# A change to a kernel

A Trainium2 kernel in raw Bass. Each change is traced through the code before it is run; then its result is given, and at the end why.

## The inputs

From the reference program:

~~~python
D_MODEL = 1024
BATCH = 1
SEQ = 256
DEPTH = 2
GRID_W = 64
CHUNK = 128
EPS = 1e-6
MIX_WIDTH = D_MODEL
RET_HEADS = 8
RET_DH = (MIX_WIDTH // 2) // RET_HEADS
RET_WIDTH = RET_HEADS * RET_DH
ROPE_BASE = 10000.0
NA_HEADS = 8
NA_DH = (MIX_WIDTH // 2) // NA_HEADS
NA_WIDTH = NA_HEADS * NA_DH
NA_WIN_R = 8
NA_WIN_C = 16
NA_QBLK = 16
AB_IN_DIM = 4 * RET_WIDTH + 3 * NA_WIDTH
SSD_INNER = 2 * D_MODEL
SSD_HEADDIM = 64
SSD_HEADS = SSD_INNER // SSD_HEADDIM
SSD_GROUPS = 4
SSD_HPG = SSD_HEADS // SSD_GROUPS
SSD_STATE = 128
SSD_CONV = 5
SSD_XBC = SSD_INNER + 2 * SSD_GROUPS * SSD_STATE
SSD_IN_DIM = SSD_INNER + SSD_XBC + 2 * SSD_HEADS
FFN_DIM = 2816
FFN_CONV = 3
N_EVEN = (DEPTH + 1) // 2
N_ODD = DEPTH // 2
DEPTH_2 = 1
HEAD_DIM = 64
MOBA_HEADS = 8
NSA_HEADS = 8
NSA_GROUPS = 2
NSA_HPG = NSA_HEADS // NSA_GROUPS
N_HEADS_TOTAL = MOBA_HEADS + NSA_HEADS
MOBA_WIDTH = MOBA_HEADS * HEAD_DIM
NSA_WIDTH = NSA_HEADS * HEAD_DIM
NSA_KV_WIDTH = NSA_GROUPS * HEAD_DIM
def setup_inputs(seed=0):
    out = dict(first_inputs(seed))
    for name, value in second_inputs(seed + 1).items():
        if name != "x":
            out[name + "_2"] = value
    return out
def setup_inputs(seed=0):
    import zlib
    import numpy as np
    out = dict(_drawn_inputs(seed))
    spreads = {}
    factors = {'c_conv_b': 3.436,
     'norm_w_2': 5.67,
     'q_norm_a_2': 8.0,
     'k_norm_a_2': 8.0,
     'q_norm_b_2': 8.0,
     'k_norm_cmp_2': 8.0,
     'k_norm_sel_2': 8.0,
     'k_norm_win_2': 8.0,
     'cmp_pos_k_2': 8.0,
     'cmp_w1_k_2': 4.325,
     'cmp_w2_k_2': 4.534,
     'cmp_pos_v_2': 8.0,
     'rel_bias_2': 3.754}
    for name, (base, spread) in spreads.items():
        noise = np.random.default_rng([zlib.crc32(name.encode()), seed]).standard_normal(out[name].shape)
        drawn = base * np.exp(spread * noise) if base else spread * noise
        out[name] = jnp.asarray(drawn.astype(out[name].dtype))
    for name, factor in factors.items():
        out[name] = (out[name] * factor).astype(out[name].dtype)
    return out
~~~

## The kernel

This version passes the check below. Parts that the changes do not touch are left out, as marked.

~~~python
from contextlib import ExitStack
import numpy as np
import concourse.bass as bass
from concourse import mybir
ALU = mybir.AluOpType
ACT = mybir.ActivationFunctionType
F32 = mybir.dt.float32
F32R = mybir.dt.float32r
AXX = mybir.AxisListType.X
P = 128
S = 256
NT = S // P
D = 1024
KD = D // P
EPS = 1e-6
NEG = -1e30
DH = 64
NH = 8
FF = 2816
FI = FF // 256
# ... lines 21 to 25 left out
GW = 64
NRAW, NHI, NLO = 4, 3, 3
SLOT = 2048
# ... lines 29 to 37 left out
    def done(self, family, key=0, by=1):
        s = self.sem(family)
        self.count[family] += by
        assert (family, key) not in self.marks or by == 16, (family, key)
        self.marks[(family, key)] = self.count[family]
        return s, by
    def at(self, family, key=0):
        s = self.sem(family)
        if self.known is None:
            return s, max(1, self.marks.get((family, key), 1))
        return s, self.known[(family, key)]
def bc(ap, axis, n):
    a = ap.unsqueeze(axis)
    shape = list(a.shape)
    shape[axis] = n
    return a.to_broadcast(shape)
def shape_constants():
    i = np.arange(P)
    ident = np.eye(P)
# ... lines 57 to 67 left out
    kc = np.arange(GW)
    c0 = np.clip(qc - 8, 0, GW - 16)[:, None]
    nm = np.where((kc[None] >= c0) & (kc[None] < c0 + 16), 0.0, NEG)
# ... lines 71 to 77 left out
    at, n = {}, 0
    for name, a in parts:
        at[name] = (n, n + a.shape[1])
        n += a.shape[1]
    table = np.concatenate([a.astype(np.float32) for _, a in parts], 1)
    pfb = np.concatenate([pf, pb], 1).astype(np.float32)
# ... lines 84 to 89 left out
    negs = np.tile(np.where(dd >= 0, 0.0, NEG)[None, :], (16, 1)).astype(np.float32)
    return at, table, pfb, onehot, negs
CONST_AT, CONST_TABLE, CONST_PFB, CONST_ONEHOT, CONST_NEGS = shape_constants()
NCONST = CONST_TABLE.shape[1]
# ... lines 94 to 101 stand in the diff
    rows.append(("ssdn", r(I["c_norm_g"][0])))
# ... lines 103 to 112 left out
def build(nc, I, out, known):
    ctx = ExitStack()
    with ctx:
        C = Counts(nc, ctx, known)
        done, at = C.done, C.at
        def sb(name, shape, dt=F32):
            return ctx.enter_context(nc.sbuf_tensor(name, shape, dt))
        PS = ctx.enter_context(nc.psum_tensor("PS", [P, 8, 512], F32))
        x = sb("x", [P, NT, D])
        hn = sb("hn", [P, NT, D])
# ... lines 123 to 126 left out
        raw = [sb(f"raw{i}", [P, SLOT]) for i in range(NRAW)]
        whi = [sb(f"whi{i}", [P, SLOT], F32R) for i in range(NHI)]
        wlo = [sb(f"wlo{i}", [P, SLOT], F32R) for i in range(NLO)]
        gpost = sb("gpost", [P, D])
        cst = sb("cst", [P, NCONST])
        rows = vector_rows(I)
        col_at, n = {}, 0
        for name, ap in rows:
# ... lines 135 to 137 left out
            col_at[name] = n
# ... lines 139 to 148 stand in the diff
        ident = cc("ident")
        def col(name, j=0):
            c = col_at[name] + j
            return cols[:, c:c + 1]
        slots, slot_no = [], {}
        def add(name, parts, width):
# ... lines 155 to 203 left out
        for n, nm in enumerate(("kc", "vc")):
# ... lines 205 to 211 left out
        for nm in ("k", "v"):
# ... lines 213 to 215 left out
        for n in range(2):
            tm(("GA", n), w2, GM + 512 * n)
            tm(("GB", n), w2, GM + D + 512 * n)
            wide((("YA", n), 0), I["w_branch_a_2"][0], 0, 512 * n, 4, 512)
# ... lines 220 to 225 stand in the diff
            if len(shape) == 2:
                v = v.rearrange("p (a b) -> p a b", a=shape[0])
            elif len(shape) == 3:
                v = v.rearrange("p (a b c) -> p a b c", a=shape[0], b=shape[1])
            return v
# ... lines 231 to 234 left out
        pfb = view(10240, 2, 512)
# ... lines 236 to 239 left out
        brow = A[:, 14516:14532]
        zt = [view(1024 * i, NT, 512) for i in range(2)]
        xs = [view(2048 + 1024 * i, NT, 512) for i in range(2)]
# ... lines 243 to 248 left out
        cvb = view(10496, 6, S)
# ... lines 250 to 256 stand in the diff
        vsw = view(7168, NT, 2, P)
# ... lines 258 to 265 left out
        kcm = view(13696, 2, P)
# ... lines 267 to 287 stand in the diff
        toe = nc.dram_tensor("t5_rows", [16, P, 384], F32, kind="Internal").ap()
        narep = nc.dram_tensor("na_rows", [NH, GW, 465], F32, kind="Internal").ap()
# ... lines 290 to 299 stand in the diff
                        .then_inc(*done(f"w_raw{n % NRAW}", n, 16))
            sp.wait_ge(*at("x", (5, NT - 1)))
            sp.dma_start(out[0].rearrange("(t p) d -> p t d", p=P), x[:, :, :]).then_inc(*done("stored", 0, 16))
            sp.wait_ge(*at("stored", 0))
# ... lines 304 to 309 stand in the diff
                nc.gpsimd.tensor_tensor(wlo[n % NLO][:, 0:width], raw[n % NRAW][:, 0:width],
                                        whi[n % NHI][:, 0:width].bitcast(F32), ALU.subtract)\
                    .then_inc(*done("w_lo", n))
        @block.tensor
        def _(pe):
            mm = nc.tensor.matmul
            def three(o, wh, wl, ah, al, first, last, moving_w):
                if moving_w:
                    mm(o, ah, wh, start=first, stop=False)
                    mm(o, ah, wl, start=False, stop=False)
                    return mm(o, al, wh, start=False, stop=last)
# ... lines 321 to 359 stand in the diff
            def to_T(name, src, nk, b0):
                for k in range(nk):
                    for t in range(NT):
                        i = tr(PS[:, b0 + k // 2, (k % 2) * S + t * P:(k % 2) * S + (t + 1) * P],
                               src[:, t, k * P:(k + 1) * P], ident)
                    i.then_inc(*done("turned", (name, k)))
# ... lines 366 to 374 stand in the diff
                for i in range(FI + 1):
# ... lines 376 to 402 stand in the diff
            pe.wait_ge(*read(("rk", 1)))
            slot_fm(("nq", 0), 2)
            slot_fm(("nq", 1), 3)
            pe.wait_ge(*at("rT", ("rq", 1)))
            pe.wait_ge(*at("rT", ("rk", 1)))
# ... lines 408 to 480 left out
            pe.wait_ge(*read(("nv", 1)))
            pe.wait_ge(*read(("nk", 1)))
            pe.wait_ge(*at("gn_c", 1))
            attention("na", [operands(h, nqT, nkT, h // 2, lambda c, h=h: nv[:, c, h * DH:(h + 1) * DH], False)
                             for h in range(NH)], lambda i: None)
# ... lines 486 to 498 stand in the diff
            i.then_inc(*done("cums"))
# ... lines 500 to 512 stand in the diff
                    slot_fm((("bc", g), 0), 0)
            def ssd(g):
# ... lines 515 to 518 left out
                else:
                    pe.wait_ge(*at("T_lo", (("y", g - 1), 3)))
# ... lines 521 to 568 left out
                if g == SG - 1:
# ... lines 570 to 576 stand in the diff
            out_proj("mo1", 8, lambda k: (8 + k) % 16)
# ... lines 578 to 584 stand in the diff
                if a >= 2:
                    pe.wait_ge(*at("hT", (a - 2, 1)))
                to_T(nm, hn[:, :, 512 * (a % 2):512 * (a % 2) + 512], 4, 4 + 2 * (a % 2))
            pe.wait_ge(*read(("qa", 1)))
# ... lines 589 to 598 left out
            pe.wait_ge(*read(("vc", 0)))
            slot_tm(("gb", 0), 0, 0, True, True, 24, 8)
            head_T("ksv", 3)
            pe.wait_ge(*read(("gb", 1)))
# ... lines 603 to 605 left out
            for a, nm in enumerate("kv"):
# ... lines 607 to 613 stand in the diff
                            c, kk = k * 256 + m * P, 8 * j + k
# ... lines 615 to 618 left out
                    i.then_inc(*done("w_used", n))
# ... lines 620 to 648 left out
            def g_blocks(n):
                for a, nm in enumerate(("GA", "GB")):
                    if n == 0:
                        pe.wait_ge(*read((("za", "zb")[a], 1)))
                    else:
                        pe.wait_ge(*read(((nm, n - 1), 1)))
                    block_tm((nm, n), 2 * a)
# ... lines 656 to 662 stand in the diff
                               for h in range(NH)], lambda i: None)
# ... lines 664 to 670 left out
            pe.wait_ge(*at("T_lo", ("y2", KD - 1)))
            y_blocks(0)
            g_blocks(1)
# ... lines 674 to 681 stand in the diff
            def high(upto):
                while nxt[0] <= min(upto, NS - 1):
                    n = nxt[0]
                    parts, width = slots[n]
                    act.wait_ge(*at(f"w_raw{n % NRAW}", n))
                    if n >= NHI:
                        act.wait_ge(*at("w_used", n - NHI))
                    act.activation(whi[n % NHI][:, 0:width], raw[n % NRAW][:, 0:width], ACT.Copy)\
                        .then_inc(*done("w_hi", n))
                    nxt[0] += 1
            def used(name):
                n = slot_no[name]
                high(n + 2)
                act.wait_ge(*at("w_used", n))
                high(n + 3)
            def sqrt_of(key, o, i, width):
                act.activation(o, i, ACT.Sqrt, scale=1.0 / width, bias=eps[0:o.shape[0], 0:1]).then_inc(*done("root", key))
            def T_hi(name, nk, kt0, b0, gains):
                for k in range(nk):
                    if k % 2 == 0:
                        act.wait_ge(*at("turned", (name, k + 1)))
                    src = PS[:, b0 + k // 2, (k % 2) * S:(k % 2 + 1) * S]
                    g = gains(k)
# ... lines 705 to 721 stand in the diff
            def ffn(l):
                for i in range(FI + 1):
                    if i < FI:
                        for q in range(4):
# ... lines 726 to 730 left out
                            act.activation(fac[i % 2][:, q, :],
                                           PS[:, 2 * (i % 2) + q // 2, (q % 2) * S:(q % 2 + 1) * S], ACT.Identity,
                                           scale=col(f"fw{l}1", j), bias=col(f"fb{l}", j)).then_inc(*done("f_ctr", (l, i, q)))
# ... lines 734 to 736 left out
                        if i >= 2:
                            act.wait_ge(*at("w_used", slot_no[("D", l, i - 2)]))
# ... lines 739 to 768 stand in the diff
                act.activation(spx[:, 1, 0:n], spx[:, 0, 0:n], ACT.Abs).then_inc(*done("sp_abs", key))
                act.wait_ge(*at("sp_abs", key))
                act.activation(spx[:, 2, 0:n], spx[:, 1, 0:n], ACT.Exp, scale=-1.0).then_inc(*done("sp_exp", key))
# ... lines 772 to 779 stand in the diff
                        i = act.activation(dst[:, t, :], PS[:, b0 + t, :], func, scale=scale)
# ... lines 781 to 840 left out
                        e.then_inc(*done("a_pt", (tag, j)))
# ... lines 842 to 852 stand in the diff
                act.dma_start(dtt[:, 4 + r, 0:w], I[nm].rearrange("a b c -> a (b c)").to_broadcast([P, w]))\
                    .then_inc(*done("load_ssd", 0, 16))
            act.dma_start(dtt[:, 6, 0:32], I["c_d_skip"].to_broadcast([P, 32])).then_inc(*done("load_ssd", 0, 16))
# ... lines 856 to 907 left out
            for j in range(5):
# ... lines 909 to 919 stand in the diff
                    src = bass.AP(toe.tensor, (NH * k + h) * P * 384 + 127, [[383, P], [1, S]])
# ... lines 921 to 948 left out
            head_norm("qb", 2)
# ... lines 950 to 956 stand in the diff
            used(("gb", 0))
# ... lines 958 to 977 left out
            act.activation(cpt[:, :, :], PS[:, 5, 0:S].rearrange("p (a b) -> p a b", a=2), ACT.Copy).then_inc(*done("c_pte"))
# ... lines 979 to 983 left out
            def g_evac(n):
# ... lines 985 to 991 stand in the diff
            high(slot_no[(("YB", 0), 0)] + 2)
# ... lines 993 to 997 left out
        def _(dve):
            tt, ts, stt3 = nc.vector.tensor_tensor, nc.vector.tensor_scalar, nc.vector.scalar_tensor_tensor
            lk = lambda ins: link(dve, "dve", ins)
            def T_lo(name, nk, kt0, b0, gains):
                for k in range(nk):
                    if k % 2 == 0:
                        dve.wait_ge(*at("T_hi", (name, k + 1)))
                    src = PS[:, b0 + k // 2, (k % 2) * S:(k % 2 + 1) * S]
                    g = gains(k)
                    stt3(out=Tl[:, kt0 + k, :], in0=src, scalar=1.0 if g is None else g,
                         in1=Th[:, kt0 + k, :].bitcast(F32), op0=ALU.mult, op1=ALU.subtract)\
# ... lines 1009 to 1035 stand in the diff
                return stt3(out=dst[:, a:a + n], in0=src[:, b:b + n], scalar=ws, in1=dst[:, a:a + n], op0=ALU.mult, op1=ALU.add)
            def ffn(l):
                for i in range(FI):
# ... lines 1039 to 1053 left out
                    tt(fpr[p][:, :, :], fac[p][:, 0:2, :], fac[p][:, 2:4, :], ALU.mult).then_inc(*done("f_prod", (l, i)))
                    dve.wait_ge(*at("f_ahi", (l, i)))
# ... lines 1056 to 1061 stand in the diff
                ts(w(3), w(2), 1.0, None, ALU.add).then_inc(*done("sp_u", key))
# ... lines 1063 to 1068 left out
                lk(tt(w(7), w(7), w(4), ALU.mult))
# ... lines 1070 to 1088 stand in the diff
            softplus("ret", 16, lg)
            lk(ts(lg, lg, -1.0, None, ALU.mult))
            def rope(nm, a, b0):
                dve.wait_ge(*at("w_used", slot_no[(nm, 1)]))
                for t in range(NT):
# ... lines 1094 to 1098 left out
                    for hf in range(2):
                        sn = bc(cc("sin")[:, DH * t + 32 * hf:DH * t + 32 * hf + 32], 1, NH)
                        i = tt(h3(tmp)[:, :, 32 * hf:32 * hf + 32], h3(src)[:, :, 32 * (1 - hf):32 * (1 - hf) + 32], sn, ALU.mult)
                    i.then_inc(*done("read_v", (nm, t)))
                    dve.wait_ge(*read((nm, t)))
                    tt(o, o, tmp, ALU.add).then_inc(*done("rope", (nm, t)))
            rope("rq", 0, 0)
            rope("rk", 1, 2)
            dve.wait_ge(*at("load_pfb"))
            def decay(h):
# ... lines 1109 to 1149 left out
            def attention(tag, n, bias, causal, write):
# ... lines 1151 to 1156 left out
                for i in range(n + 2):
                    if i < n:
# ... lines 1159 to 1161 left out
                        for t in range(NT):
                            nk = P if causal and t == 0 else S
                            o = nc.vector.tensor_tensor_reduce(
                                out=sc[i % 2][:, t, 0:nk], in0=PS[:, 4 + i % 2, t * S:t * S + nk], in1=bias(i, t),
                                scale=1.0, scalar=-3e38, op0=ALU.add, op1=ALU.max,
                                accum_out=st[:, 64 + 2 * (i % 4) + t:65 + 2 * (i % 4) + t])
# ... lines 1168 to 1173 left out
            def na_write(j, rc, o):
# ... lines 1175 to 1184 stand in the diff
            for t in range(NT):
# ... lines 1186 to 1192 stand in the diff
                .then_inc(*done("la"))
            dve.wait_ge(*at("la"))
            def ssd_conv(g, j):
# ... lines 1196 to 1198 left out
                for k in (0, 1, 3, 4):
                    for m in range(2):
                        i = taps(cvb[:, 2 * j + m, :], PS[:, b, m * S:(m + 1) * S], col(f"cw{k}", ch(m)), k - 2)
# ... lines 1202 to 1209 stand in the diff
                c, r, hf = u // 4, (u // 2) % 2, u % 2
# ... lines 1211 to 1215 left out
            def ssd(g):
# ... lines 1217 to 1270 left out
                dve.wait_ge(*at("root", ("s", g)))
# ... lines 1272 to 1276 left out
            for j in range(3):
# ... lines 1278 to 1287 stand in the diff
                    dve.wait_ge(*at("q_sq", (nm, t)))
                    i = nc.vector.tensor_reduce(st[:, 104 + 8 * t:112 + 8 * t], h3(sqb[:, t, :]), AXX, ALU.add)
                i.then_inc(*done("q_ss", nm))
                dve.wait_ge(*at("root", ("q", nm)))
                lk(nc.vector.reciprocal(st[:, 136:152], st[:, 120:136]))
                if a >= 2:
                    dve.wait_ge(*at("turned", (("qa", "ka")[a - 2], 3)))
# ... lines 1295 to 1308 left out
            def windows(a, b):
# ... lines 1310 to 1317 left out
                i.then_inc(*done("read_v", (("kc", "vc")[a], 0)))
                dve.wait_ge(*read((("kc", "vc")[a], 0)))
            dve.wait_ge(*at("w_used", slot_no[("vc", 0)]))
# ... lines 1321 to 1327 stand in the diff
                    .then_inc(*done("x_lo", a))
# ... lines 1329 to 1388 left out
            for n in range(2):
                for a, nm in enumerate(("YA", "YB")):
                    dve.wait_ge(*read(((("GA", "GB")[a], n), 1)))
                    dve.wait_ge(*at("w_used", slot_no[((nm, n), 0)]))
# ... lines 1393 to 1405 stand in the diff
                for hf in range(2):
# ... lines 1407 to 1434 left out
~~~

## The check

Each version is built for the chip and then run in the instruction-level simulator with its race detector on. The run must end, and the outputs must be finite and agree with the reference within bounds. A version can fail by a data race, a semaphore race, a deadlock, NaN or inf, wrong values, a read of memory that it has not written, or a refusal by the build. The simulator fills memory that was never written with NaN and refuses most reads of bytes that still belong to an earlier tile.

## Change 1, to the kernel above

~~~diff
--- before.py
+++ after.py
@@ -94,8 +94,8 @@
 def vector_rows(I):
     r = lambda ap: ap.rearrange("(k p) -> k p", p=P)
     rows = []
+    rows.append(("mix1", r(I["norm_mix_pre"][1])))
     for l in range(2):
-        rows.append((f"mix{l}", r(I["norm_mix_pre"][l])))
         rows.append((f"ffn{l}", r(I["norm_ffn_pre"][l])))
     rows.append(("sec", r(I["norm_w_2"][0])))
     rows.append(("gn", r(I["ab_ret_gn_g"][0])))
@@ -139,10 +139,12 @@
             n += k
         NR = -(-(n + 1) // P)
         qn = NR * P
-        cols = sb("cols", [P, NR * P + 8])
+        cols = sb("cols", [P, NR * P + 16])
+        col_at["mix0"] = NR * P + 8
         st = sb("st", [P, 160])
         eps = sb("eps", [P, 1])
-        A = sb("arena", [P, 15000])
+        sqj = sb("sqj", [P, 512])
+        A = sb("arena", [P, 14800])
         def cc(name):
             a, b = CONST_AT[name]
             return cst[:, a:b]
@@ -220,6 +222,7 @@
             wide((("YB", n), 0), I["w_branch_b_2"][0], 0, 512 * n, 4, 512)
         dn("fo", I["w_out_2"][0], 4)
         NS = len(slots)
+        by_vector = {slot_no[("D", l, i)] for l in range(2) for i in range(FI)}
         def view(a, *shape):
             n = int(np.prod(shape))
             v = A[:, a:a + n]
@@ -250,7 +253,6 @@
         qk = view(12032, 2, NT, P)
         stt = view(12544, 2, 512)
         dtt = view(13568, 12, 64)
-        ssx = view(14336, 0 or 1, 512)
         qaT, kaT, qbT = (view(1024 * i, 4, S) for i in range(3))
         va, za, zb = (view(3072 + 1024 * i, NT, 512) for i in range(3))
         kswT = view(6144, 4, S)
@@ -267,21 +269,24 @@
         kcT = view(13952, 32)
         w2c = view(13984, 2, 2, DH)
         gb = view(14240, NT, 24)
-        cpr = view(14300, NT, P)
-        cpt = view(14560, NT, P)
+        cpr = view(14288, NT, P)
+        cpt = view(14544, NT, P)
         sg = [view(1024 * i, NT, 512) for i in range(2)]
         fac = [view(1024 * i, 4, S) for i in range(2)]
         fpr = [view(2048 + 512 * i, 2, S) for i in range(2)]
-        rowb = view(0, NR + 1, P)
-        oneh = A[0:32, 1024:1408]
-        negs = A[0:16, 1408:1792]
-        relb = A[0:32, 1792:1808]
+        rowb = view(6144, NR + 1, P)
+        rowm = A[0:8, 7040:7168]
+        oneh = A[0:32, 7168:7552]
+        negs = A[0:16, 7552:7936]
+        relb = A[0:32, 7936:7952]
         t5r = A[0:16, 13600:13984]
         chain = {}
         def link(eng, name, ins):
             chain[name] = chain.get(name, 0) + 1
             ins.then_inc(*done(name + "_chain", chain[name]))
             eng.wait_ge(*at(name + "_chain", chain[name]))
+        def low(n):
+            return at("w_lo_v" if n in by_vector else "w_lo", n)
         def read(key):
             by_scalar = known is None or ("read_a", key) in known
             return at("read_a" if by_scalar else "read_v", key)
@@ -290,10 +295,28 @@
         block = ctx.enter_context(nc.Block())
         @block.sync
         def _(sp):
-            sp.dma_start(x[:, :, :], I["x"][0].rearrange("(t p) d -> p t d", p=P)).then_inc(*done("load_x", 0, 16))
+            def set_up_loads():
+                sp.dma_start(cst[:, P:NCONST], I["const_table"][:, P:NCONST]).then_inc(*done("load_cst", 0, 16))
+                sp.wait_ge(*at("rows_clear"))
+                for name, ap in rows:
+                    c = col_at[name]
+                    sp.dma_start(rowb[c % P:c % P + ap.shape[0], c // P, :], ap).then_inc(*done("load_rows", 0, 16))
+                for j, nm in enumerate(("q_norm_a_2", "k_norm_a_2", "q_norm_b_2", "k_norm_sel_2", "k_norm_win_2", "k_norm_cmp_2")):
+                    sp.dma_start(rowb[j:j + 1, NR, :].rearrange("p (r d) -> p r d", r=2),
+                                 bc(I[nm], 1, 2)).then_inc(*done("load_rows", 0, 16))
+                sp.dma_start(oneh, I["const_onehot"]).then_inc(*done("load_t5", 0, 16))
+                sp.dma_start(negs, I["const_negs"]).then_inc(*done("load_t5", 0, 16))
+                sp.dma_start(relb, I["rel_bias_2"]).then_inc(*done("load_t5", 0, 16))
+                sp.dma_start(brow, I["ab_ret_decay_logit"].rearrange("a b c -> a (b c)").to_broadcast([P, 16]))\
+                    .then_inc(*done("load_dl", 0, 16))
+                sp.dma_start(narep, bc(I["ab_na_rpb"][0].rearrange("h a b -> h (a b)"), 1, GW)).then_inc(*done("na_rows", 0, 16))
+            for t in range(NT):
+                sp.dma_start(x[:, t, :], I["x"][0, t * P:(t + 1) * P]).then_inc(*done(f"load_x{t}", 0, 16))
             for n, (parts, width) in enumerate(slots):
+                if n == NRAW:
+                    set_up_loads()
                 if n >= NRAW:
-                    sp.wait_ge(*at("w_lo", n - NRAW))
+                    sp.wait_ge(*low(n - NRAW))
                 for (nk, nc_, a, b), src in parts:
                     dst = raw[n % NRAW][:, 0:nk * nc_].rearrange("p (k c) -> p k c", k=nk)[:, :, a:b]
                     sp.dma_start(dst, src.rearrange("(k p) c -> p k c", p=P))\
@@ -304,6 +327,8 @@
         @block.gpsimd
         def _(pool):
             for n, (parts, width) in enumerate(slots):
+                if n in by_vector:
+                    continue
                 pool.wait_ge(*at("w_hi", n))
                 if n >= NLO:
                     pool.wait_ge(*at("w_used", n - NLO))
@@ -321,39 +346,44 @@
                 mm(o, wh, ah, start=first, stop=False)
                 mm(o, wh, al, start=False, stop=False)
                 return mm(o, wl, ah, start=False, stop=last)
-            def slot_tm(name, b0, kt0, first, last, ncol=512, nk=4):
+            def slot_tm(name, b0, kt0, first, last, ncol=512, nk=4, fresh=None):
                 n = slot_no[name]
-                pe.wait_ge(*at("w_lo", n))
+                pe.wait_ge(*low(n))
                 h, l = whi[n % NHI], wlo[n % NLO]
                 for k in range(nk):
+                    if fresh:
+                        pe.wait_ge(*at("T_lo", (fresh, kt0 % KD + k)))
                     for t in range(NT):
                         i = three(PS[:, b0 + t, 0:ncol], h[:, k * ncol:(k + 1) * ncol], l[:, k * ncol:(k + 1) * ncol],
                                   Th[:, kt0 + k, t * P:(t + 1) * P], Tl[:, kt0 + k, t * P:(t + 1) * P],
                                   first and k == 0, last and k == nk - 1, True)
                 i.then_inc(*done("w_used", n))
-            def block_tm(name, b0):
-                slot_tm((name, 0), b0, 0, True, False)
-                slot_tm((name, 1), b0, 4, False, True)
-            def slot_fm(name, b):
+            def block_tm(name, b0, fresh=None):
+                slot_tm((name, 0), b0, 0, True, False, fresh=fresh)
+                slot_tm((name, 1), b0, 4, False, True, fresh=fresh)
+            def slot_fm(name, b, fresh=None):
                 n = slot_no[name]
-                pe.wait_ge(*at("w_lo", n))
+                pe.wait_ge(*low(n))
                 h, l = whi[n % NHI], wlo[n % NLO]
                 for m in range(2):
                     for k in range(KD):
+                        if fresh and m == 0:
+                            pe.wait_ge(*at("T_lo", (fresh, k)))
                         c = k * 256 + m * P
                         i = three(PS[:, b, m * S:(m + 1) * S], h[:, c:c + P], l[:, c:c + P], Th[:, k, :], Tl[:, k, :],
                                   k == 0, k == KD - 1, False)
                 i.then_inc(*done("w_used", n))
             def slot_dn(name, ah, al, first, last):
                 n = slot_no[name]
-                pe.wait_ge(*at("w_lo", n))
+                pe.wait_ge(*low(n))
                 h, l = whi[n % NHI], wlo[n % NLO]
-                for k in range(2):
-                    for t in range(NT):
-                        for hf in range(2):
-                            c = k * D + hf * 512
-                            i = three(PS[:, 4 + 2 * t + hf, :], h[:, c:c + 512], l[:, c:c + 512], ah(k, t), al(k, t),
-                                      first and k == 0, last and k == 1, True)
+                for k, t in ((0, 0), (1, 0), (0, 1), (1, 1)) if last else ((0, 0), (0, 1), (1, 0), (1, 1)):
+                    for hf in range(2):
+                        c = k * D + hf * 512
+                        i = three(PS[:, 4 + 2 * t + hf, :], h[:, c:c + 512], l[:, c:c + 512], ah(k, t), al(k, t),
+                                  first and k == 0, last and k == 1, True)
+                    if last and (k, t) == (1, 0):
+                        i.then_inc(*done("sum_0", n))
                 i.then_inc(*done("w_used", n))
             def tr(o, src, idn):
                 return nc.tensor.transpose(o, src, idn)
@@ -366,9 +396,10 @@
             def norm_T(l):
                 pe.wait_ge(*at("n_hn", (l, NT - 1)))
                 to_T(("n", l), hn, KD, 0)
-                pe.wait_ge(*at("T_lo", (("n", l), KD - 1)))
-            def out_proj(name, n, kt_of):
+            def out_proj(name, n, kt_of, fresh=None):
                 for j in range(n):
+                    if fresh:
+                        pe.wait_ge(*at("T_lo", (fresh, 2 * j + 1)))
                     slot_dn((name, j), lambda k, t: Th[:, kt_of(2 * j + k), t * P:(t + 1) * P],
                             lambda k, t: Tl[:, kt_of(2 * j + k), t * P:(t + 1) * P], j == 0, j == n - 1)
             def ffn(l):
@@ -376,27 +407,32 @@
                     if i < FI:
                         if i >= 2:
                             pe.wait_ge(*at("f_conv", (l, i - 2)))
-                        slot_fm(("G", l, i), 2 * (i % 2))
+                        slot_fm(("G", l, i), 2 * (i % 2), ("n", 2 * l + 1) if i == 0 else None)
+                        if i == 0:
+                            pe.wait_ge(*at("T_lo", (("n", 2 * l + 1), KD - 1)))
                         slot_fm(("V", l, i), 2 * (i % 2) + 1)
                     if i >= 1:
                         pe.wait_ge(*at("f_alo", (l, i - 1)))
                         p = (i - 1) % 2
                         slot_dn(("D", l, i - 1), lambda k, t: aTh[:, p, k, t * P:(t + 1) * P],
                                 lambda k, t: aTl[:, p, k, t * P:(t + 1) * P], i == 1, i == FI)
-            pe.wait_ge(*at("load_cst"))
+            pe.wait_ge(*at("load_ident"))
+            pe.wait_ge(*at("load_mix0"))
+            tr(PS[:, 7, 0:8], rowm, ident[0:8, 0:8]).then_inc(*done("mix0_T"))
+            norm_T(0)
+            block_tm("rq", 0, ("n", 0))
             pe.wait_ge(*at("load_rows"))
             for r in range(NR):
-                i = tr(PS[:, r // 4, (r % 4) * P:(r % 4 + 1) * P], rowb[:, r, :], ident)
-            i = tr(PS[:, 3, 0:8], rowb[0:8, NR, :], ident[0:8, 0:8])
+                i = tr(PS[:, 4 + r // 4, (r % 4) * P:(r % 4 + 1) * P], rowb[:, r, :], ident)
+            i = tr(PS[:, 6, 0:8], rowb[0:8, NR, :], ident[0:8, 0:8])
             pe.wait_ge(*at("load_t5"))
-            mm(PS[0:16, 2, 0:384], relb, oneh, start=True, stop=True).then_inc(*done("set_up"))
-            pe.wait_ge(*at("t5_sum"))
-            pe.wait_ge(*at("cols"))
-            norm_T(0)
-            block_tm("rq", 0)
+            pe.wait_ge(*at("mix0_col"))
+            mm(PS[0:16, 7, 0:384], relb, oneh, start=True, stop=True).then_inc(*done("set_up"))
             block_tm("rk", 2)
             pe.wait_ge(*read(("rq", 1)))
             block_tm("rv", 0)
+            pe.wait_ge(*at("cols_act"))
+            pe.wait_ge(*at("cols"))
             for a, nm in enumerate(("rq", "rk")):
                 pe.wait_ge(*at("rope", (nm, 1)))
                 to_T(nm, rqk[a], 4, 4 + 2 * a)
@@ -486,13 +522,11 @@
             pe.wait_ge(*at("y0"))
             pe.wait_ge(*at("a_o", ("na", NH - 1)))
             to_T("y0", hn, KD, 0)
-            pe.wait_ge(*at("T_lo", ("y0", KD - 1)))
-            out_proj("mo0", 4, lambda k: 8 + k)
+            out_proj("mo0", 4, lambda k: 8 + k, "y0")
             norm_T(1)
             ffn(0)
             norm_T(2)
-            pe.wait_ge(*at("T_lo", (("n", 2), KD - 1)))
-            slot_tm(("dt", 0), 0, 0, True, True, 64, 8)
+            slot_tm(("dt", 0), 0, 0, True, True, 64, 8, fresh=("n", 2))
             pe.wait_ge(*at("la"))
             for j, (m, c, dr) in enumerate((("gt", 0, 0), ("lt", 1, 1), ("le", 1, 0), ("ge", 0, 1))):
                 i = mm(PS[:, 4, 32 * j:32 * j + 32], cc(m), dtt[:, 2 + c, 32 * dr:32 * dr + 32], start=True, stop=True)
@@ -500,13 +534,13 @@
             def ssd_slot(g, j):
                 if j == 0:
                     if g >= 1:
-                        pe.wait_ge(*read((("bc", g - 1), 0)))
+                        pe.wait_ge(*at("c_cnv", (g - 1, 2)))
                     slot_tm((("z", g), 0), 0, 0, True, False)
                 elif j == 1:
                     slot_tm((("z", g), 1), 0, 4, False, True)
                 elif j in (2, 3):
                     if g >= 1:
-                        pe.wait_ge(*read((("xs", g - 1), j - 2)))
+                        pe.wait_ge(*at("c_cnv", (g - 1, j - 2)))
                     slot_fm((("xs", g), j - 2), j)
                 else:
                     pe.wait_ge(*read((("z", g), 1)))
@@ -570,7 +604,7 @@
                     pe.wait_ge(*at("T_lo", (("y", g), 3)))
             for j in range(5):
                 if j == 0:
-                    pe.wait_ge(*at("dt_in"))
+                    pe.wait_ge(*at("sp_x", "ssd"))
                 ssd_slot(0, j)
             for g in range(SG):
                 ssd(g)
@@ -578,7 +612,7 @@
             norm_T(3)
             ffn(1)
             norm_T(4)
-            block_tm("qa", 0)
+            block_tm("qa", 0, ("n", 4))
             block_tm("ka", 2)
             def head_T(nm, a):
                 pe.wait_ge(*read((nm, 1)))
@@ -607,7 +641,7 @@
                 pe.wait_ge(*at("x_lo", a))
                 for j in range(2):
                     n = slot_no[("w1" + nm, j)]
-                    pe.wait_ge(*at("w_lo", n))
+                    pe.wait_ge(*low(n))
                     h, l = whi[n % NHI], wlo[n % NLO]
                     for m in range(2):
                         for k in range(8):
@@ -656,7 +690,7 @@
             def y_blocks(n):
                 for a, nm in enumerate(("YA", "YB")):
                     if n:
-                        pe.wait_ge(*at("mrg", (n - 1, a)))
+                        pe.wait_ge(*at("mrg_p", (n - 1, a)))
                     slot_tm(((nm, n), 0), 4 + 2 * a, 8 + 4 * a, True, True)
             pe.wait_ge(*read(("va", 1)))
             attention("moba", [operands(h, qaT, kaT, h // 2, lambda c, h=h: va[:, c, h * DH:(h + 1) * DH], True)
@@ -674,8 +708,7 @@
             y_blocks(1)
             pe.wait_ge(*at("mrg", (1, 1)))
             to_T("mrg", hn, KD, 0)
-            pe.wait_ge(*at("T_lo", ("mrg", KD - 1)))
-            out_proj("fo", 4, lambda k: k)
+            out_proj("fo", 4, lambda k: k, "mrg")
         @block.scalar
         def _(act):
             nxt = [0]
@@ -705,17 +738,37 @@
                     act.activation(Th[:, kt0 + k, :], src, ACT.Identity, scale=1.0 if g is None else g)\
                         .then_inc(*done("T_hi", (name, k)))
             def norm(l, gain):
-                act.wait_ge(*at("n_ss", l))
-                sqrt_of(("n", l), st[:, 2:4], st[:, 0:2], D)
+                for t in range(NT):
+                    if l:
+                        act.wait_ge(*at("x", (l - 1, t)))
+                    else:
+                        act.wait_ge(*at("eps"))
+                        act.wait_ge(*at(f"load_x{t}"))
+                    act.activation(hn[:, t, :], x[:, t, :], ACT.Square, accum_out=st[:, t:t + 1]).then_inc(*done("n_ss", (l, t)))
+                    act.wait_ge(*at("n_ss", (l, t)))
+                    sqrt_of(("n", l, t), st[:, 2 + t:3 + t], st[:, t:t + 1], D)
+                if l == 0:
+                    act.wait_ge(*at("mix0_T"))
+                    act.activation(cols[:, col_at["mix0"]:col_at["mix0"] + 8], PS[:, 7, 0:8], ACT.Copy)\
+                        .then_inc(*done("mix0_col"))
+                    high(0)
+                    act.wait_ge(*at("mix0_col"))
                 T_hi(("n", l), KD, 0, 0, lambda k: col(gain, k))
-            def post(l, last, vec):
-                used(last)
-                for j in range(4):
-                    i = act.activation(hn[:, j // 2, (j % 2) * 512:(j % 2 + 1) * 512], PS[:, 4 + j, :], ACT.Square,
-                                       accum_out=st[:, 4 + j:5 + j])
-                i.then_inc(*done("p_ss", l))
-                act.wait_ge(*at("p_sum", l))
-                sqrt_of(("p", l), st[:, 10:12], st[:, 8:10], D)
+            def post(l, last):
+                n = slot_no[last]
+                high(n + 2)
+                act.activation(st[:, 157:158], eps[:, 0:1], ACT.Sqrt)
+                for t in range(NT):
+                    act.wait_ge(*at(("sum_0", "w_used")[t], n))
+                    for hf in range(2):
+                        b = 4 + 2 * t + hf
+                        if (t, hf) != (0, 0):
+                            act.wait_ge(*at("p_ss", (l, (0, 0, 1)[2 * t + hf - 1], (0, 1, 0)[2 * t + hf - 1])))
+                        act.activation(sqj[:, :], PS[:, b, :], ACT.Square, accum_out=st[:, b:b + 1])\
+                            .then_inc(*done("p_ss", (l, t, hf)))
+                    act.wait_ge(*at("p_sum", (l, t)))
+                    sqrt_of(("p", l, t), st[:, 10 + t:11 + t], st[:, 8 + t:9 + t], D)
+                high(n + 3)
             def load_gpost(l):
                 src = (I["norm_mix_post"], I["norm_ffn_post"])[l % 2][l // 2:l // 2 + 1, :]
                 act.dma_start(gpost[:, :], src.to_broadcast([P, D])).then_inc(*done("load_gpost", l, 16))
@@ -739,30 +792,17 @@
                         act.wait_ge(*at("f_prod", (l, i)))
                         act.activation(aTh[:, i % 2, :, :], fpr[i % 2][:, :, :], ACT.Copy).then_inc(*done("f_ahi", (l, i)))
                         high(slot_no[("V", l, i)] + 3)
-            act.wait_ge(*at("rows_clear"))
-            act.dma_start(cst[:, :], I["const_table"]).then_inc(*done("load_cst", 0, 16))
-            for name, ap in rows:
-                c = col_at[name]
-                act.dma_start(rowb[c % P:c % P + ap.shape[0], c // P, :], ap).then_inc(*done("load_rows", 0, 16))
-            for j, nm in enumerate(("q_norm_a_2", "k_norm_a_2", "q_norm_b_2", "k_norm_sel_2", "k_norm_win_2", "k_norm_cmp_2")):
-                act.dma_start(rowb[j:j + 1, NR, :].rearrange("p (r d) -> p r d", r=2),
-                              bc(I[nm], 1, 2)).then_inc(*done("load_rows", 0, 16))
-            act.dma_start(oneh, I["const_onehot"]).then_inc(*done("load_t5", 0, 16))
-            act.dma_start(negs, I["const_negs"]).then_inc(*done("load_t5", 0, 16))
-            act.dma_start(relb, I["rel_bias_2"]).then_inc(*done("load_t5", 0, 16))
-            act.dma_start(brow, I["ab_ret_decay_logit"].rearrange("a b c -> a (b c)").to_broadcast([P, 16]))\
-                .then_inc(*done("load_dl", 0, 16))
-            act.dma_start(narep, bc(I["ab_na_rpb"][0].rearrange("h a b -> h (a b)"), 1, GW)).then_inc(*done("na_rows", 0, 16))
-            load_gpost(0)
-            act.wait_ge(*at("set_up"))
-            act.wait_ge(*at("eps"))
-            for b in range((NR + 3) // 4):
-                n = min(4, NR - 4 * b) * P
-                i = act.activation(cols[:, 512 * b:512 * b + n], PS[:, b, 0:n], ACT.Copy)
-            i.then_inc(*done("cols_act"))
-            act.wait_ge(*at("t5_sum"))
-            act.dma_start(toe, bc(t5r, 1, P)).then_inc(*done("t5_out", 0, 16))
-            act.dma_start(pfb[:, :, :], I["const_pfb"].rearrange("p (a b) -> p a b", a=2)).then_inc(*done("load_pfb", 0, 16))
+            act.dma_start(cst[:, 0:P], I["const_table"][:, 0:P]).then_inc(*done("load_ident", 0, 16))
+            act.dma_start(rowm, I["norm_mix_pre"][0].rearrange("(k p) -> k p", p=P)).then_inc(*done("load_mix0", 0, 16))
+            def set_up():
+                act.wait_ge(*at("set_up"))
+                for b in range((NR + 3) // 4):
+                    n = min(4, NR - 4 * b) * P
+                    i = act.activation(cols[:, 512 * b:512 * b + n], PS[:, 4 + b, 0:n], ACT.Copy)
+                i.then_inc(*done("cols_act"))
+                act.wait_ge(*at("t5_sum"))
+                act.dma_start(toe, bc(t5r, 1, P)).then_inc(*done("t5_out", 0, 16))
+                act.dma_start(pfb[:, :, :], I["const_pfb"].rearrange("p (a b) -> p a b", a=2)).then_inc(*done("load_pfb", 0, 16))
             def softplus(key, neg, n):
                 spx = spxs[key]
                 act.wait_ge(*at("sp_x", key))
@@ -772,8 +812,11 @@
                 act.wait_ge(*at("sp_u", key))
                 act.activation(spx[:, 4, 0:n], spx[:, 3, 0:n], ACT.Ln).then_inc(*done("sp_ln", key))
             norm(0, "mix0")
+            high(3)
+            load_gpost(0)
+            high(slot_no[("rk", 0)] + 1)
+            set_up()
             softplus("ret", True, 16)
-            high(2)
             def copy_block(nm, dst, b0, scale=1.0, func=ACT.Copy):
                 for t in range(NT):
                     if func == ACT.Copy:
@@ -842,11 +885,11 @@
             high(slot_no[("rg", 1)] + 3)
             attention("na", NH, False)
             T_hi("y0", KD, 8, 0, lambda k: col("gn", k) if k < 4 else None)
-            post(0, ("mo0", 3), 0)
+            post(0, ("mo0", 3))
             norm(1, "ffn0")
             load_gpost(1)
             ffn(0)
-            post(1, ("D", 0, FI - 1), 1)
+            post(1, ("D", 0, FI - 1))
             norm(2, "mix1")
             load_gpost(2)
             for r, (nm, w) in enumerate((("c_dt_bias", 64), ("c_a_log", 64))):
@@ -909,11 +952,11 @@
                 ssd_evac(0, j)
             for g in range(SG):
                 ssd(g)
-            post(2, ("mo1", 7), 2)
+            post(2, ("mo1", 7))
             norm(3, "ffn1")
             load_gpost(3)
             ffn(1)
-            post(3, ("D", 1, FI - 1), 3)
+            post(3, ("D", 1, FI - 1))
             norm(4, "sec")
             def load_tb(k):
                 for h in range(NH):
@@ -950,7 +993,7 @@
             used(("vc", 0))
             head_T("qb", 2, qbT, (qn + 7, qn + 7))
             for a in range(2):
-                act.wait_ge(*at("x_c", a))
+                act.wait_ge(*read((("kc", "vc")[a], 0)))
                 act.activation(Th[:, 8 + 2 * a:10 + 2 * a, :].rearrange("p a (b c) -> p (a b) c", c=32), XC[a][:, :, :],
                                ACT.Copy).then_inc(*done("x_hi", a))
             head_norm("ksv", 2)
@@ -985,7 +1028,7 @@
                 for a, nm in enumerate(("GA", "GB")):
                     used(((nm, n), 1))
                     if n:
-                        act.wait_ge(*at("mrg", (n - 1, a)))
+                        act.wait_ge(*(at("mrg_p", (n - 1, 0)) if a == 0 else at("mrg", (n - 1, 1))))
                     copy_block((nm, n), sg[a], 2 * a, func=ACT.Sigmoid)
             g_evac(0)
             T_hi("y2", KD, 8, 4, lambda k: None)
@@ -1009,27 +1052,23 @@
                         .then_inc(*done("T_lo", (name, k)))
             def norm(l, gain):
                 for t in range(NT):
-                    i = nc.vector.tensor_tensor_reduce(out=hn[:, t, :], in0=x[:, t, :], in1=x[:, t, :], scale=1.0,
-                                                       scalar=0.0, op0=ALU.mult, op1=ALU.add, accum_out=st[:, t:t + 1])
-                i.then_inc(*done("n_ss", l))
-                dve.wait_ge(*at("root", ("n", l)))
-                lk(nc.vector.reciprocal(st[:, 0:2], st[:, 2:4]))
-                for t in range(NT):
+                    dve.wait_ge(*at("root", ("n", l, t)))
+                    lk(nc.vector.reciprocal(st[:, t:t + 1], st[:, 2 + t:3 + t]))
                     ts(hn[:, t, :], x[:, t, :], st[:, t:t + 1], None, ALU.mult).then_inc(*done("n_hn", (l, t)))
                 T_lo(("n", l), KD, 0, 0, lambda k: col(gain, k))
-            def post(l):
-                dve.wait_ge(*at("p_ss", l))
-                tt(st[:, 8:10], st[:, 4:8:2], st[:, 5:8:2], ALU.add).then_inc(*done("p_sum", l))
-                dve.wait_ge(*at("root", ("p", l)))
-                lk(nc.vector.reciprocal(st[:, 8:10], st[:, 10:12]))
+            def post(l, last):
                 dve.wait_ge(*at("load_gpost", l))
                 for t in range(NT):
-                    for hf in range(2):
-                        i = stt3(out=hn[:, t, hf * 512:(hf + 1) * 512], in0=PS[:, 4 + 2 * t + hf, :], scalar=st[:, 8 + t:9 + t],
-                                 in1=gpost[:, hf * 512:(hf + 1) * 512], op0=ALU.mult, op1=ALU.mult)
-                lk(i)
-                for t in range(NT):
-                    lk(tt(x[:, t, :], x[:, t, :], hn[:, t, :], ALU.add))
+                    b, m = 4 + 2 * t, hn[:, t, :]
+                    dve.wait_ge(*at("p_ss", (l, t, 0)))
+                    tt(m[:, 0:512], PS[:, b, :], gpost[:, 0:512], ALU.mult)
+                    dve.wait_ge(*at("p_ss", (l, t, 1)))
+                    tt(st[:, 8 + t:9 + t], st[:, b:b + 1], st[:, b + 1:b + 2], ALU.add).then_inc(*done("p_sum", (l, t)))
+                    lk(tt(m[:, 512:D], PS[:, b + 1, :], gpost[:, 512:D], ALU.mult))
+                    dve.wait_ge(*at("root", ("p", l, t)))
+                    lk(nc.vector.reciprocal(st[:, 14 + t:15 + t], st[:, 10 + t:11 + t]))
+                    stt3(out=x[:, t, :], in0=m, scalar=st[:, 14 + t:15 + t], in1=x[:, t, :], op0=ALU.mult, op1=ALU.add)\
+                        .then_inc(*done("x", (l, t)))
             def taps(dst, src, ws, shift):
                 n = S - abs(shift)
                 a, b = (-shift, 0) if shift < 0 else (0, shift)
@@ -1056,6 +1095,11 @@
                     if i >= 2:
                         dve.wait_ge(*at("w_used", slot_no[("D", l, i - 2)]))
                     tt(aTl[:, p, :, :], fpr[p][:, :, :], aTh[:, p, :, :].bitcast(F32), ALU.subtract).then_inc(*done("f_alo", (l, i)))
+                    n = slot_no[("D", l, i)]
+                    dve.wait_ge(*at("w_hi", n))
+                    dve.wait_ge(*at("w_used", n - NLO))
+                    tt(wlo[n % NLO][:, :], raw[n % NRAW][:, :], whi[n % NHI][:, :].bitcast(F32), ALU.subtract)\
+                        .then_inc(*done("w_lo_v", n))
             def softplus(key, n, dst):
                 w = lambda k: spxs[key][:, k, 0:n]
                 dve.wait_ge(*at("sp_exp", key))
@@ -1070,19 +1114,17 @@
                 lk(tt(w(7), w(7), w(6), ALU.add))
                 lk(tt(w(7), w(7), w(2), ALU.mult))
                 lk(stt3(out=dst, in0=w(0), scalar=0.0, in1=w(7), op0=ALU.max, op1=ALU.add))
+            nc.vector.memset(st[:, :], 0.0)
             nc.vector.memset(eps[:, :], EPS).then_inc(*done("eps"))
             nc.vector.memset(rowb[:, :, :], 0.0).then_inc(*done("rows_clear"))
+            dve.wait_ge(*at("eps"))
+            for t in range(NT):
+                dve.wait_ge(*at(f"load_x{t}"))
+            norm(0, "mix0")
             dve.wait_ge(*at("set_up"))
-            lk(nc.vector.tensor_copy(cols[:, qn:qn + 6], PS[:, 3, 0:6]))
-            lk(ts(cols[:, qn + 6:qn + 8], cols[:, qn:qn + 3:2], DH ** -0.5, None, ALU.mult))
-            dve.wait_ge(*at("load_t5"))
-            tt(t5r, PS[0:16, 2, 0:384], negs, ALU.add).then_inc(*done("t5_sum"))
-            dve.wait_ge(*at("cols_act"))
-            dve.wait_ge(*at("t5_sum"))
-            nc.vector.memset(st[:, :], 0.0).then_inc(*done("cols"))
-            dve.wait_ge(*at("cols"))
-            dve.wait_ge(*at("load_x"))
-            norm(0, "mix0")
+            lk(nc.vector.tensor_copy(cols[:, qn:qn + 6], PS[:, 6, 0:6]))
+            tt(t5r, PS[0:16, 7, 0:384], negs, ALU.add).then_inc(*done("t5_sum"))
+            ts(cols[:, qn + 6:qn + 8], cols[:, qn:qn + 3:2], DH ** -0.5, None, ALU.mult).then_inc(*done("cols"))
             dve.wait_ge(*at("load_dl"))
             ts(spxs["ret"][:, 0, 0:16], brow, -1.0, None, ALU.mult).then_inc(*done("sp_x", "ret"))
             dve.wait_ge(*at("sp_x", "ret"))
@@ -1175,10 +1217,10 @@
                 return tt(hn[:, :, 512 + DH * j:512 + DH * (j + 1)], o, bc(rc, 2, DH), ALU.mult)
             attention("na", NH, lambda i, t: nabias[:, i, 128 - 128 * t:384 - 128 * t], False, na_write)
             T_lo("y0", KD, 8, 0, lambda k: col("gn", k) if k < 4 else None)
-            post(0)
+            post(0, ("mo0", 3))
             norm(1, "ffn0")
             ffn(0)
-            post(1)
+            post(1, ("D", 0, FI - 1))
             norm(2, "mix1")
             dve.wait_ge(*at("load_ssd"))
             dve.wait_ge(*at("w_used", slot_no[("dt", 0)]))
@@ -1186,7 +1228,6 @@
                 i = tt(spxs["ssd"][:, 0, 64 * t:64 * t + 64], PS[:, t, 0:64], dtt[:, 4, :], ALU.add)
             i.then_inc(*done("sp_x", "ssd"))
             dve.wait_ge(*at("sp_x", "ssd"))
-            nc.vector.memset(ssx[:, 0, 0:1], 0.0).then_inc(*done("dt_in"))
             softplus("ssd", 128, dtt[:, 0:2, :].rearrange("p a b -> p (a b)"))
             dve.wait_ge(*at("ssd_a"))
             stt3(out=dtt[:, 2:4, :], in0=dtt[:, 0:2, :], scalar=-1.0, in1=bc(dtt[:, 5, :], 1, 2), op0=ALU.mult, op1=ALU.mult)\
@@ -1202,8 +1243,6 @@
                     if k < 4:
                         lk(i)
                 i.then_inc(*done("c_cnv", (g, j)))
-                dve.wait_ge(*at("c_cnv", (g, j)))
-                nc.vector.memset(ssx[:, 0, 1:2], 0.0).then_inc(*done("read_v", ((("xs", "xs", "bc")[j], g), (0, 1, 0)[j])))
             def hb(v, n=8):
                 return v.rearrange("p (h d) -> p h d", h=n)
             def decay_rows(g, u):
@@ -1278,10 +1317,10 @@
                 ssd_conv(0, j)
             for g in range(SG):
                 ssd(g)
-            post(2)
+            post(2, ("mo1", 7))
             norm(3, "ffn1")
             ffn(1)
-            post(3)
+            post(3, ("D", 1, FI - 1))
             norm(4, "sec")
             def head_norm(nm, a, b0):
                 for t in range(NT):
@@ -1321,7 +1360,6 @@
             windows(0, 0)
             windows(1, 1)
             for a in range(2):
-                nc.vector.memset(st[:, 152 + a:153 + a], 0.0).then_inc(*done("x_c", a))
                 dve.wait_ge(*at("x_hi", a))
                 tt(Tl[:, 8 + 2 * a:10 + 2 * a, :].rearrange("p a (b c) -> p (a b) c", c=32), XC[a][:, :, :],
                    Th[:, 8 + 2 * a:10 + 2 * a, :].rearrange("p a (b c) -> p (a b) c", c=32).bitcast(F32), ALU.subtract)\
@@ -1393,13 +1431,13 @@
                     for t in range(NT):
                         o = hn[:, t, 512 * n:512 * n + 512]
                         i = tt(o if a == 0 else sg[1][:, t, :], sg[a][:, t, :], PS[:, 4 + 2 * a + t, :], ALU.mult)
-                    lk(i)
+                    i.then_inc(*done("mrg_p", (n, a)))
                     if a == 1:
+                        dve.wait_ge(*at("mrg_p", (n, 1)))
                         for t in range(NT):
                             o = hn[:, t, 512 * n:512 * n + 512]
                             i = tt(o, o, sg[1][:, t, :], ALU.add)
-                        lk(i)
-                    nc.vector.memset(st[:, 154:155], 0.0).then_inc(*done("mrg", (n, a)))
+                        i.then_inc(*done("mrg", (n, 1)))
             T_lo("mrg", KD, 0, 0, lambda k: None)
             dve.wait_ge(*at("w_used", slot_no[("fo", 3)]))
             for t in range(NT):
~~~

### Trace

**Step 1. Hunks in order.**
- `vector_rows`: "mix0" leaves the packed rows. `cols` grows to `NR * P + 16`, with mix0 at `NR * P + 8`. `sqj` [128,512] is added and the arena shrinks to 14800.
- `by_vector`: the low halves of the "D" slots move from Pool to Vector under `w_lo_v`. `low(n)` chooses the semaphore.
- Views: `ssx` goes, `cpr`/`cpt` shift, `rowb` moves to 6144, and `rowm`, `oneh`, `negs`, `relb` follow it.
- Sync: x loads per tile, and `set_up_loads` runs at n == 4. `load_cst` now covers columns P onward; `load_ident` on the scalar queue covers the identity.
- PE: `slot_tm`, `block_tm`, `slot_fm`, `out_proj` take `fresh`. `slot_dn` reorders its last slot and adds `sum_0`. `norm_T` loses its final wait. Set-up moves to banks 4-7 after the rq block.
- Scalar and Vector: `norm` and `post` work per tile, with new `x`, `p_ss`, `p_sum`, `root` keys.
- Vector: dummy memsets go (`dt_in`, `x_c`, part of `mrg`), and waits become `sp_x`, `c_cnv`, `read`, `mrg_p`.

**Step 2. Space and set-up views.** The arena loses 200 columns, `sqj` adds 512 and `cols` 8: net 320 fp32, or 1280 bytes per partition. The full total cannot be formed. `cpt` ends at 14544 + 256 = 14800, exactly the arena's end, and `brow` ends at 14532. `cpr` 14288-14544 begins where `gb` (14240 + 48) ends. `rowb` starts at 6144 and `rowm` at 7040, which leaves room for seven blocks of 128, so NR must be 6 to keep the `rows_clear` memset off `rowm`. The packing lines are left out; the widths (eight of 44, six of 24, a few small ones) packed without straddling 128 give about six. No fault is shown here.

**Step 3. Column vectors.** `norm(0)` on Scalar copies `PS[:, 7, 0:8]` into mix0's columns and waits on `mix0_col` before `T_hi`. Vector's `T_lo` waits for `T_hi`, hence for the columns. The later product into bank 7 waits on `mix0_col`. That use of bank 7 is ordered.

**Step 4. Can `fresh` start a matmul too early?** The new `norm_T` is
`pe.wait_ge(*at("n_hn", (l, NT - 1)))` then `to_T(("n", l), hn, KD, 0)`.
With b0 = 0, transposed block k lands in `PS[:, b0 + k // 2, (k % 2) * S ...]`: k = 0,1 in bank 0, k = 2,3 in bank 1, k = 4,5 in bank 2, k = 6,7 in bank 3. The removed line, `pe.wait_ge(*at("T_lo", (("n", l), KD - 1)))`, held PE until every one of those banks had been read.

The next PE work is `block_tm("rq", 0, ("n", 0))`, which calls `slot_tm(("rq", 0), 0, 0, True, False, fresh=("n", 0))`. First trip: k = 0, wait on `T_lo (("n",0), 0)`. Then t = 0 writes `PS[:, 0, 0:512]` and t = 1 writes `PS[:, 1, 0:512]`, both with start=True.

What has been read by then? `T_lo` for k = 0 runs after `dve.wait_ge(*at("T_hi", (name, k + 1)))`, so `T_hi` 0 and 1 are done and Vector has read block 0. Block 1's `T_lo` still has to read bank 0, columns 256-511. `T_hi` 2 and 3 and `T_lo` 2 and 3 still have to read bank 1.

**Step 5. Does another wait hold PE back?** `pe.wait_ge(*low(n))` for ("rq", 0) asks for Pool's subtraction. Pool needs `w_hi` of slot 0, which Scalar issues by `high(0)` inside `norm(0)`, before `T_hi`. Pool can therefore finish slot 0 independently of `T_lo`. Scalar's later `high(3)` comes after `T_hi`, but it supplies slots 1-3, not slot 0. PE's order against `T_lo` 1 is nothing but the wait for `T_lo` 0.

The overlap is therefore real: after `T_lo` 0 increments, Vector starts `T_lo` 1 on bank 0 while PE issues a matmul over all of bank 0 on the same partitions. The Trainium skill's PSUM page says that two engines on one bank and quadrant at once raise a collision, and that the hardware does not arbitrate. Here even the same bytes are involved: the matmul's start replaces block 1 before its low half is taken, and may replace blocks 2 and 3 before Scalar reads them.

The k = 1 trip waits for `T_lo` 1, too late for the write at k = 0. The last trip of slot 0, k = 3, and all of slot 1 add nothing: the damage is in the first trip.

**Step 6. Same pattern elsewhere.** `slot_fm(("G", l, 0), 0, ("n", ...))` writes bank 0 after `T_lo` 0 while `T_lo` 1 reads that bank. `slot_tm(("dt", 0), 0, ...)` and `block_tm("qa", 0, ("n", 4))` write banks 0 and 1 likewise. By contrast `out_proj` with "y0" and "mrg" reads through banks 0-3 and writes banks 4-7, so there `fresh` guards only `Th` and `Tl`, as it should.

**Step 7. Constants.** PE's wait on `load_cst` is gone, and the diff adds no other. Rope reads `cc("sin")`, in columns past P. Vector reaches it after `set_up`, which PE's matmul increments behind `load_rows` and `load_t5`, and after `load_dl`; those three loads count other DMAs from the sync queue. The skill's DMA page says completion is not FIFO per issuing engine and names the DMA's own semaphore as the ordering available. Lines inside rope are left out, so a wait there cannot be excluded. This is a second suspected race, later than step 5.

**Step 8. post.** In the last slot the pairs run (0,0),(1,0),(0,1),(1,1) as (k,t), so `sum_0` fires after banks 4 and 5 are complete. Scalar squares bank 4, then Vector reads it on `p_ss`, while Scalar goes on to 5 and PE to 6 and 7. The engines stay on different banks, and `sqj` rewrites follow the previous `p_ss`. `x` is written after the `root` of its tile, and the next `norm` waits for `x (l-1, t)`. These handoffs close.

**Step 9. D slots on Vector.** Its write waits on `w_hi` and `w_used` n - 3; Pool skips the slot, and PE and sync use `low`. At i = 0, `high(V0 + 3)` covers D0 if slots follow PE's order. For D1 Scalar must raise `w_hi` before it waits on `f_prod` 2; the deciding lines of `ffn` are left out.

**Step 10. Removed memsets.** `mrg_p` (n,0) is waited by PE and Scalar, and (n,1) comes before the add that increments `mrg`. `c_cnv` stands on the last tap reading the bank, so `ssd_slot` loses nothing. `sp_x` "ssd" stands on the last add that reads banks 0 and 1. These close.

**Step 11. Weighing.** The bank overlap of step 5 has no ordering edge on any schedule and comes at the very first projection, before rope's constants and before any D slot. Wrong values would follow from it, but the race detector should meet the unordered accesses first. The forecast is a data race on PSUM banks 0 and 1 between the rq matmul and the remaining `T_hi`/`T_lo` reads.

Verdict before the run: it fails with a data race (chance of passing: 4 in 100).

### Result

The version failed with a data race.

~~~text
PsumBankConflict: PSUM bank conflict (core 0): PE WRITE(PS) and the earlier DVE READ(PS) both use PSUM bank 0, partitions 0-31, and nothing orders them: the earlier instruction is DVE instruction #9 and engine PE is only synchronized with DVE instructions through #8.
Prior Instruction I-8955 : DVE TensorScalarPtr out=[dt.float32r@Tl_set+256:[[4096, 128], [1, 256]]] in=[dt.float32@PS_set+256:[[4096, 128], [1, 256]], dt.float32@cols_set+777:[[784, 128], [1, 1]], dt.float32@Th_set+256:[[4096, 128], [1, 256]]] op0=AluOpType.mult reverse0=False op1=AluOpType.subtract reverse1=False apply_transpose=False is_tensor_scalar_addr=False is_scalar_tensor_tensor=True is_tensor_tensor_scan=False negate_second_output=False  update:S[T_lo]++1
Current Instruction I-805 :  PE Matmult wait:S[T_lo]>=1 out=[dt.float32@PS_set:[[4096, 128], [1, 512]]] in=[dt.float32r@whi0_set:[[2048, 128], [1, 512]], dt.float32r@Th_set:[[4096, 128], [1, 128]]] start_tensor_calc=True stop_tensor_calc=False tile_size=(128, 128) tile_position=(0, 0) 
~~~

## Trying a fix

Steps 4 and 5 found it: PE's matmul into bank 0, waiting `T_lo` >= 1, meets DVE #9 at `PS` + 256, block 1. Moving `norm_T` to banks 4-7, `mix0` to bank 3, keeps `fresh` and mends step 6; step 7's missing `load_cst` wait returns.

~~~diff
--- before.py
+++ after.py
@@ -396,5 +396,5 @@
             def norm_T(l):
                 pe.wait_ge(*at("n_hn", (l, NT - 1)))
-                to_T(("n", l), hn, KD, 0)
+                to_T(("n", l), hn, KD, 4)
             def out_proj(name, n, kt_of, fresh=None):
                 for j in range(n):
@@ -419,7 +419,8 @@
             pe.wait_ge(*at("load_ident"))
             pe.wait_ge(*at("load_mix0"))
-            tr(PS[:, 7, 0:8], rowm, ident[0:8, 0:8]).then_inc(*done("mix0_T"))
+            tr(PS[:, 3, 0:8], rowm, ident[0:8, 0:8]).then_inc(*done("mix0_T"))
             norm_T(0)
             block_tm("rq", 0, ("n", 0))
+            pe.wait_ge(*at("load_cst"))
             pe.wait_ge(*at("load_rows"))
             for r in range(NR):
@@ -750,9 +751,9 @@
                 if l == 0:
                     act.wait_ge(*at("mix0_T"))
-                    act.activation(cols[:, col_at["mix0"]:col_at["mix0"] + 8], PS[:, 7, 0:8], ACT.Copy)\
+                    act.activation(cols[:, col_at["mix0"]:col_at["mix0"] + 8], PS[:, 3, 0:8], ACT.Copy)\
                         .then_inc(*done("mix0_col"))
                     high(0)
                     act.wait_ge(*at("mix0_col"))
-                T_hi(("n", l), KD, 0, 0, lambda k: col(gain, k))
+                T_hi(("n", l), KD, 0, 4, lambda k: col(gain, k))
             def post(l, last):
                 n = slot_no[last]
@@ -1056,5 +1057,5 @@
                     lk(nc.vector.reciprocal(st[:, t:t + 1], st[:, 2 + t:3 + t]))
                     ts(hn[:, t, :], x[:, t, :], st[:, t:t + 1], None, ALU.mult).then_inc(*done("n_hn", (l, t)))
-                T_lo(("n", l), KD, 0, 0, lambda k: col(gain, k))
+                T_lo(("n", l), KD, 0, 4, lambda k: col(gain, k))
             def post(l, last):
                 dve.wait_ge(*at("load_gpost", l))
~~~

The projections write banks 0-3 while the normalised blocks are read from banks 4-7. Each `n_hn` follows `post`'s last reads of banks 4-7, and set-up, `cums`, the D slots and `head_T` reuse them only after PE has waited for the last `T_lo`. Bank 3 is free again before `rk`. The `load_cst` wait reaches Vector through `set_up`. Space is unchanged. The main risk is a hidden second fault in left-out lines, such as arena reuse or the `ffn` order. Chance of passing: 77 in 100.

The patched version passed the check.

The pass confirms that moving the norm blocks to banks 4-7 cures the fault: the projections keep their per-block `fresh` waits and write banks that nobody is reading. The `load_cst` wait makes the set-up transposes wait for columns that they do not read. It answers a suspicion that rests on left-out rope lines, and no run tested it alone. The patched version was not run on a chip.

## Why change 1 failed

The PSUM page's rule decides the case: two engines on one bank and quadrant need an order, whichever bytes they touch. `fresh` orders the operands in `Th` and `Tl`, not the bank. Before the change, PE waited for the last `T_lo` of the norm, so blocks and projections could share banks 0 and 1.

A run on a chip could go wrong too: by that page the hardware neither arbitrates nor stalls, and here the write can also replace bytes not yet read.

The trace in hindsight. The forecast was right, and by the real cause: steps 4 and 5 found it. One sentence of step 5 is too narrow. The damage is not only in the first trip, because the k = 1 and k = 2 trips also write bank 1 while `T_lo` 3 may still have to read it; from k = 3 on, every block of banks 0 and 1 has been read.

`cols` has a row length of 784 in the message, so NR = (784 - 16) / 128 = 6, which settles the guess in step 2; the room below `rowm` asks only that NR be at most 6. The repeats in step 6 (G, dt, qa) follow from the same code, but the failing run stopped before them; the patched version moves their norm blocks as well.

Step 7 rested on left-out rope lines. The patched version has PE wait on `load_cst` before set-up, so that Vector is ordered after it through `set_up`; whether the failing version would have met that second race was not run. The slot order in step 9 also rested on unseen lines.

To carry over. When one wait on the last block of a PSUM evacuation is split into per-block waits, check which bank the waiting matmul writes: a per-block wait guards the SBUF operand, not the other blocks still unread in that bank.
